# A change to a kernel

A Trainium2 kernel in Tile. Each change is traced through the code before it is run; then its result is given, and at the end why.

## The inputs

From the reference program:

~~~python
D_MODEL = 2048
BATCH = 1
SEQ = 256
DEPTH = 1
CHUNK = 64
SWA_Q_HEADS = 16
SWA_KV_HEADS = 4
SWA_HEAD_DIM = 64
SWA_GROUP = SWA_Q_HEADS // SWA_KV_HEADS
WINDOW = 128
WINDOW_CHUNKS = WINDOW // CHUNK
BAND = (WINDOW_CHUNKS + 1) * CHUNK
SWA_Q_W = SWA_Q_HEADS * SWA_HEAD_DIM
SWA_KV_W = SWA_KV_HEADS * SWA_HEAD_DIM
GDN_HEADS = 8
GDN_HEAD_DIM = 128
GDN_W = GDN_HEADS * GDN_HEAD_DIM
CONV_WIDTH = 4
IN_SIZES = (SWA_Q_W, SWA_KV_W, SWA_KV_W, GDN_W, GDN_W, GDN_W, GDN_W,
            GDN_HEADS, GDN_HEADS, D_MODEL, D_MODEL)
IN_WIDTH = sum(IN_SIZES)
N_GROUPS = 4
EXPERTS_PER_GROUP = 8
N_EXPERTS = N_GROUPS * EXPERTS_PER_GROUP
TOP_K = 2
EXPERT_FF = 512
DEEPNORM_ALPHA = (2 * DEPTH) ** 0.25
DEEPNORM_BETA = (8 * DEPTH) ** -0.25
LN_EPS = 1e-5
RMS_EPS = 1e-6
NEG_INF = -1e30
kernel_name = 'hybrid_swa_gdn_hier_moe_deepnorm_adaln'
_first_inputs = setup_inputs
_narrow_inputs = setup_inputs
~~~

The reference program's inputs, by name, type and shape:

~~~text
x: float32 [1, 256, 2048]
c: float32 [1, 2048]
w_ada: float32 [1, 2048, 12288]
b_ada: float32 [1, 12288]
w_in: float32 [1, 2048, 9744]
conv_w: float32 [1, 4, 3072]
swa_sinks: float32 [1, 16]
gdn_a_log: float32 [1, 8]
gdn_dt_bias: float32 [1, 8]
gdn_norm_w: float32 [1, 128]
w_proj_a: float32 [1, 1024, 2048]
w_proj_b: float32 [1, 1024, 2048]
w_out: float32 [1, 2048, 2048]
ln1_g: float32 [1, 2048]
ln1_b: float32 [1, 2048]
w_router_group: float32 [1, 2048, 4]
b_router_group: float32 [1, 4]
w_router_expert: float32 [1, 2048, 32]
b_router_expert: float32 [1, 32]
w_gate_up: float32 [1, 32, 2048, 1024]
w_down: float32 [1, 32, 512, 2048]
ln2_g: float32 [1, 2048]
ln2_b: float32 [1, 2048]
~~~

## The kernel

This version passes the check below. Parts that the changes do not touch are left out, as marked.

~~~python
import math
from contextlib import ExitStack
import concourse.bass as bass
import concourse.tile as tile
from concourse import mybir
from concourse.bass import ds
from concourse._compat import with_exitstack
F32 = mybir.dt.float32
F32R = mybir.dt.float32r
AF = mybir.ActivationFunctionType
ALU = mybir.AluOpType
AX = mybir.AxisListType
PSUM = bass.MemoryType.PSUM
P = 128
D = 2048
KT = D // P
S = 256
NT = S // P
CH = 64
HQ = 16
GH = 8
HG = 4
NE = 32
EPG = 8
NGRP = 4
FF = 512
CAP = 64
ALPHA = 2.0 ** 0.25
LN_EPS = 1e-5
RMS_EPS = 1e-6
NW1 = 4
LATE = 6
NW2 = 7
PER = (1.5, 1.5, 1.3, 0.7)
ADA = (0.3, 1.0, 1.0, 0.8, 0.6, 0.3)
_C = {}
# ... lines 37 to 41 left out
CW = _o
_S = {}
# ... lines 44 to 48 left out
SW = _o
@with_exitstack
def tile_block(ctx: ExitStack, tc: tile.TileContext, A: dict, out: bass.AP, dbg=None, upto=99):
    nc = tc.nc
    V, SC, G, T = nc.vector, nc.scalar, nc.gpsimd, nc.tensor
    MUL, ADD, SUB = ALU.mult, ALU.add, ALU.subtract
    cp = ctx.enter_context(tc.tile_pool(name="cp", bufs=1))
    wp = ctx.enter_context(tc.tile_pool(name="wp", bufs=4))
    def wload(src):
        w = wp.tile([P, 2048], F32, tag="w", name="w")
        nc.sync.dma_start(w, src)
        return w
    def dump(name, ap):
        if dbg is not None:
            dbg(name, ap)
    cst = cp.tile([P, CW], F32, name="cst")
    sml = cp.tile([P, SW], F32, name="sml")
    rows = cp.tile([20, 512], F32, name="rows")
    nc.scalar.dma_start(sml, A["small"])
    nc.scalar.dma_start(cst, A["cst"])
    nc.scalar.dma_start(rows[0:4, :], A["b24"][4:8, :])
    nc.scalar.dma_start(rows[4:20, :], A["lnr"])
    def C(n):
        o, w = _C[n]
        return cst[:, o:o + w]
    def SM(n):
        o, w = _S[n]
        return sml[:, o:o + w]
    ident, ones = C("ident"), C("ones")
    epsl = cp.tile([P, 1], F32, name="epsl")
    epsr = cp.tile([P, 1], F32, name="epsr")
    G.memset(epsl, LN_EPS)
    G.memset(epsr, RMS_EPS)
    def ln_stats(src, nm):
        st = cp.tile([P, 4, 6], F32, tag="st", name=f"st{nm}", bufs=2)
        for j in range(4):
            V.bn_stats(st[:, j, :], src[:, j * 512:(j + 1) * 512])
        mv = cp.tile([P, 2], F32, tag="mv", name=f"mv{nm}", bufs=4)
        V.bn_aggr(mv, st)
        rs = cp.tile([P, 1], F32, tag="rs", name=f"rs{nm}", bufs=4)
        SC.activation(rs, mv[:, 1:2], AF.Sqrt, bias=epsl)
        V.reciprocal(rs, rs)
        return mv[:, 0:1], rs
    def ln_affine(dst, src, mu, rs, g, b, cols):
        V.scalar_tensor_tensor(dst[:, cols], src[:, cols], mu, g[:, cols], op0=SUB, op1=MUL)
        V.scalar_tensor_tensor(dst[:, cols], dst[:, cols], rs, b[:, cols], op0=MUL, op1=ADD)
    csil = cp.tile([P, KT], F32, name="csil")
    SC.activation(csil, SM("c"), AF.Silu)
    crep = cp.tile([P, KT, 32], F32, name="crep")
    V.tensor_copy(crep, csil.unsqueeze(2).to_broadcast([P, KT, 32]))
    sh2c = cp.tile([P, KT], F32, name="sh2c")
    sc2c = cp.tile([P, KT], F32, name="sc2c")
    R = "right"
    pre = ExitStack()
    up = ExitStack()
    ps_w = pre.enter_context(tc.tile_pool(name="ps_w", bufs=2, space=PSUM))
    ps_a = pre.enter_context(tc.tile_pool(name="ps_a", bufs=1, space=PSUM))
    ps_g = pre.enter_context(tc.tile_pool(name="ps_g", bufs=5, space=PSUM))
    r1 = pre.enter_context(tc.tile_pool(name="r1", bufs=1, side=R))
    gd = up.enter_context(tc.tile_pool(name="gd", bufs=1, side=R))
    r2 = up.enter_context(tc.tile_pool(name="r2", bufs=1, side=R))
    def pg(nm):
        return ps_g.tile([P, 512], F32, tag="g", name=nm)
    def spread(p, src, q):
        n = src.shape[0]
        T.matmul(p, ident[:n, q:q + 1].to_broadcast([n, p.shape[0]]), src, start=True, stop=True)
    def ada_first():
        pa = ps_a.tile([P, 512], F32, tag="ada", name="ada1")
# ... lines 117 to 121 left out
        for j in range(4):
            T.matmul(pa[32 * j:32 * j + 32, :], ident[:20, j:j + 1].to_broadcast([20, 32]), rows,
                     start=False, stop=True)
        mr = cp.tile([P, 512], F32, tag="mr", name="mr1")
        SC.copy(mr, pa)
        mod_cols(mr, sc1c, 1.0)
    mrs = {}
    def ada_steps(which):
        for i in which:
            acc = r1.tile([P, D], F32, tag="acc", name=f"acc{i}")
# ... lines 132 to 139 left out
            pa = ps_a.tile([P, 512], F32, tag="ada", name=f"ada{i}")
            late = range(KT - LATE, KT) if i == 5 else ()
            for j in range(4):
                T.matmul(pa[32 * j:32 * j + 32, :], ones[:, :32], acc[:, 512 * j:512 * j + 512],
                         start=True, stop=not late)
            for k in late:
                yield
# ... lines 147 to 150 left out
            mr = cp.tile([P, 512], F32, tag="mr2" if i == 2 else "mr", name=f"mr{i}")
            SC.copy(mr, pa)
            mrs[i] = mr
            if i in (0, 3, 4):
                mod_cols(mr, {0: sh1c, 3: sh2c, 4: sc2c}[i], float(i == 4))
            yield
    ada = ada_steps((2, 3, 4, 5))
    def mod_cols(mr, dst, add1):
        p = pg("mc")
        for m in range(4):
            T.transpose(p[:, m * P:(m + 1) * P], mr[:, m * P:(m + 1) * P], ident)
        src = p.rearrange("p (m j r) -> p j m r", m=4, j=4)[:, :, :, 0]
        V.tensor_scalar(dst.rearrange("p (j m) -> p j m", j=4), src, 1.0, float(add1), op0=MUL, op1=ADD)
    uh = r2.tile([P, KT, S], F32R, name="uh")
    ul = r2.tile([P, KT, S], F32R, name="ul")
    sh1c = cp.tile([P, KT], F32, name="sh1c")
    sc1c = cp.tile([P, KT], F32, name="sc1c")
    xT = r1.tile([P, KT, S], F32, tag="M0", name="xT")
    for t in range(NT):
        x0 = wp.tile([P, D], F32, tag="w", name=f"x0{t}")
        nc.sync.dma_start(x0, A["x"][t * P:(t + 1) * P, :])
        mu, rs = ln_stats(x0, f"a{t}")
        V.tensor_scalar(x0, x0, mu, rs, op0=SUB, op1=MUL)
        for kq in range(4):
            p = pg(f"xt{t}{kq}")
            for k in range(4):
                T.transpose(p[:, k * P:(k + 1) * P], x0[:, (4 * kq + k) * P:(4 * kq + k + 1) * P], ident)
            SC.copy(xT[:, 4 * kq:4 * kq + 4, t * P:(t + 1) * P], p.rearrange("p (k s) -> p k s", k=4))
    def fold(add):
        for k in range(KT):
            if add:
# ... lines 182 to 184 left out
                else:
                    V.tensor_scalar(xT[:, k, :], xT[:, k, :], sc1c[:, k:k + 1], sh1c[:, k:k + 1], op0=MUL, op1=ADD)
                SC.copy(uh[:, k, :], xT[:, k, :])
                V.tensor_tensor(ul[:, k, :], xT[:, k, :], uh[:, k, :].bitcast(F32), op=SUB)
            else:
# ... lines 190 to 194 left out
    def split(w, n=1024):
        h = r1.tile([P, n], F32R, tag="wh", name="wh", bufs=3)
        lo = r1.tile([P, n], F32R, tag="wl", name="wl", bufs=2)
        SC.copy(h, w)
        V.tensor_tensor(lo, w, h.bitcast(F32), op=SUB)
        return h, lo
    def mm3(p, a, b, first, last):
        T.matmul(p, a[0], b[0], start=first, stop=False)
        T.matmul(p, a[0], b[1], start=False, stop=False)
        T.matmul(p, a[1], b[0], start=False, stop=last)
    jobs, held = [], {}
    def pieces(todo):
        for m, use in todo:
            st = {}
            def prep(hf, m=m, st=st):
                if hf == 0:
                    st["w"] = wload(A["w_in"][m])
                return split(st["w"][:, hf * 1024:(hf + 1) * 1024])
            def fin(sp, hf, m=m, st=st, use=use):
                h, lo = sp
                if hf == 0:
                    st["p"] = ps_w.tile([P, 512], F32, tag="ws", name=f"ws{m}")
                p = st["p"]
                for k in range(8):
                    kk = slice(k * P, (k + 1) * P)
                    K = 8 * hf + k
                    mm3(p[:, :S], (h[:, kk], lo[:, kk]), (uh[:, K, :], ul[:, K, :]), K == 0, K == KT - 1)
                    if k % 2 and k < 7:
                        yield
                if hf:
                    use(p[:, :S])
            for hf in range(2):
                jobs.append((lambda hf=hf, prep=prep: prep(hf), lambda sp, hf=hf, fin=fin: fin(sp, hf)))
    def run(chain=None, per=1.0, adas=0.0, steps=None, drain=True, split_at=None):
        c = a = 0.0
# ... lines 230 to 233 left out
        for i, (_, fin) in enumerate(todo):
            cur, held["n"] = held["n"], (jobs[i + 1][0]() if i + 1 < len(jobs) else None)
            sub = fin(cur)
            for _ in range(4):
                c += per / 4
                while chain is not None and c >= 1.0:
                    c -= next(chain, None) or 1.0
                a += adas / 4
                while a >= 1.0:
                    next(steps if steps is not None else ada, None)
                    a -= 1.0
                next(sub, None)
            for _ in sub:
                pass
        del jobs[:len(todo)]
        if drain and chain is not None:
            for _ in chain:
                pass
    def hilo(h, lo, src):
        SC.copy(h, src)
        V.tensor_tensor(lo, src, h.bitcast(F32), op=SUB)
    beta = gd.tile([P, NT, GH], F32, name="beta")
    cum = gd.tile([P, NT, GH], F32, name="cum")
    ecum = gd.tile([P, NT, GH], F32, name="ecum")
    kdw = gd.tile([P, NT, GH], F32, name="kdw")
    dec = gd.tile([P, 2 * NT, GH], F32, name="dec")
    def gates():
        gg = gd.tile([P, NT, GH], F32, name="gg")
        baT = gd.tile([16, S], F32, name="baT")
# ... lines 263 to 275 left out
        e1 = gd.tile([P, NT, GH], F32, name="e1")
        d1 = gd.tile([P, NT, GH], F32, name="d1")
        l1 = gd.tile([P, NT, GH], F32, name="l1")
        zz = gd.tile([P, NT, GH], F32, name="zz")
        ea = gd.tile([P, GH], F32, name="ea")
# ... lines 281 to 315 left out
    U = NT * HG
    g0s = [None, None]
    o_t = [None, None]
    def conv_todo(gi):
        g0s[gi] = r2.tile([P, 16, S], F32, tag=f"X{2 - gi}", name=f"G0{gi}")
        def use(m, ps):
            mi = 12 * gi + m
            y = g0s[gi][:, m, :]
            SC.activation(y, ps, AF.Copy, scale=conv[:, mi, 3:4])
            for sft in (1, 2, 3):
                V.scalar_tensor_tensor(y[:, sft:], ps[:, :S - sft], conv[:, mi, 3 - sft:4 - sft], y[:, sft:],
                                       op0=MUL, op1=ADD)
            if m % 4 == 3:
                SC.activation(g0s[gi][:, m - 3:m + 1, :], g0s[gi][:, m - 3:m + 1, :], AF.Silu)
        return [(20 + 12 * gi + m, lambda ps, m=m: use(m, ps)) for m in range(12)]
    def gdn(gi):
        h0 = gi * HG
# ... lines 333 to 335 left out
        g1 = r1.tile([P, 1024 + 7 * 512], F32, tag="G1", name=f"G1{gi}")
        vt = g1[:, 0:1024].rearrange("p (t h d) -> p t h d", t=NT, h=HG)
        b5 = [g1[:, 1024 + 512 * j:1536 + 512 * j] for j in range(7)]
        def u3(ap):
            return ap.rearrange("p (u i) -> p u i", u=U)
        def ub(ap):
            return ap.unsqueeze(1).to_broadcast([P, U, 64])
        nn = gd.tile([P, 2, NT, HG], F32, tag="nn", name=f"nn{gi}")
        rn = gd.tile([P, 2, NT, HG], F32, tag="rn", name=f"rn{gi}", bufs=2)
        scr = gd.tile([P, P], F32, tag="scr", name=f"scr{gi}")
        for t in range(NT):
# ... lines 347 to 354 left out
            yield
        SC.activation(nn, nn, AF.Sqrt, bias=epsr)
        V.reciprocal(rn, nn)
        wj = gd.tile([P, NT, HG], F32, tag="wj", name=f"wj{gi}")
        wk = gd.tile([P, NT, HG], F32, tag="wk", name=f"wk{gi}")
# ... lines 360 to 370 left out
        cg = gd.tile([P, NT, HG], F32, tag="cg", name=f"cg{gi}")
# ... lines 372 to 376 left out
        pr = pg(f"pr{gi}")
# ... lines 378 to 381 left out
        V.tensor_tensor(u3(dg), u3(pr), cgu, op=SUB)
# ... lines 383 to 402 left out
        lev = C("lev").rearrange("p (l i) -> p l i", l=6)
        def each(dst, L, Rr):
            for u in range(U):
                for c in range(2):
                    r = slice(64 * c, 64 * c + 64)
                    T.matmul(u3(dst)[r, u, :], u3(L)[r, u, :], Rr(u)[r, :], start=True, stop=True)
        for l in range(6):
            py = pg(f"py{gi}{l}")
            each(py, BT, (lambda u: C("id64")) if l == 0 else (lambda u: u3(Tm)[:, u, :]))
            V.tensor_tensor(u3(Y), u3(py), ub(lev[:, l, :]), op=MUL)
            yield
            prr = pg(f"prr{gi}{l}")
            each(prr, Y, (lambda u: C("id64")) if l == 0 else (lambda u: u3(Rm)[:, u, :]))
            if l == 0:
                G.tensor_tensor(u3(Tm), ub(C("id64")), u3(Y), op=SUB)
                V.tensor_tensor(u3(Rm), ub(C("id64")), u3(prr), op=SUB)
            else:
                if l < 5:
                    pt = pg(f"ptt{gi}{l}")
                    each(pt, Rm, lambda u: u3(Y)[:, u, :])
                    V.tensor_tensor(Tm, Tm, pt, op=SUB)
                V.tensor_tensor(Rm, Rm, prr, op=SUB)
            yield
        f = lambda ap: ap.rearrange("p (h d) -> p h d", h=HG)
        X, Vn, St = f(b5[0]), f(b5[1]), f(b5[5])
        o = gd.tile([P, NT, HG, P], F32, tag="o", name=f"o{gi}", bufs=2)
        o_t[gi] = o
        for ci in range(2 * NT):
# ... lines 431 to 449 left out
            for h in range(HG):
                T.matmul(p2_[r, h, :], u3(Rm)[r, t * HG + h, :], xs[:, h, :], start=True, stop=True)
            SC.copy(Vn[r], p2_[r])
            yield
            if ci < 2 * NT - 1:
# ... lines 455 to 470 left out
        ssq = gd.tile([P, NT, HG], F32, tag="ssq", name=f"ssq{gi}")
        rq = gd.tile([P, NT, HG], F32, tag="rq", name=f"rq{gi}")
# ... lines 473 to 477 left out
        V.tensor_tensor(ssq, ssq, rq, op=MUL)
        SC.activation(ssq, ssq, AF.Sqrt, bias=epsr, scale=1.0 / 128)
        V.reciprocal(ssq, ssq)
        V.tensor_tensor(ssq, ssq, rq, op=MUL)
# ... lines 482 to 484 left out
    at = {}
    oh, ol = [None, None], [None, None]
    def attn_todo():
        def to(i):
            return lambda ps: SC.copy(a0[:, i, :], ps)
        return [(i, to(i)) for i in range(12)]
    def attn_bias():
        shr1 = gd.tile([P, KT, 32], F32, name="shr1")
        V.tensor_copy(shr1, sh1c.unsqueeze(2).to_broadcast([P, KT, 32]))
        bc = gd.tile([P, 4], F32, name="bc")
        for q in (2, 0, 1):
# ... lines 496 to 503 left out
            bs = gd.tile([P, 512], F32, tag="bs", name=f"bs{q}")
            SC.copy(bs, pb)
            pc = pg(f"qc{q}")
            for m in range(4):
# ... lines 508 to 519 left out
    def attn_soft(kv):
# ... lines 521 to 531 left out
        mx = r2.tile([P, NT, 4], F32, tag="mx", name=f"mx{kv}", bufs=2)
# ... lines 533 to 538 left out
        nm = r2.tile([P, NT, 4], F32, tag="nm", name=f"nm{kv}", bufs=2)
        es = r2.tile([P, NT, 4], F32, tag="es", name=f"es{kv}", bufs=2)
# ... lines 541 to 549 left out
        sm_ = r2.tile([P, NT, 4], F32, tag="sm", name=f"sm{kv}", bufs=2)
        yield
        for h in range(4):
            b, hb = h // 2, h % 2
            for r0, t, src, k0, k1 in ((0, 0, s0[:, h, :], 0, 64), (64, 0, s0[:, h, :], 0, 128),
                                       (0, 1, s1[b][:, hb, :], 0, 192), (64, 1, s1[b][:, hb, :], 64, 256)):
                SC.activation(Pt[r0:r0 + 64, h, t * P + k0:t * P + k1], src[r0:r0 + 64, k0:k1], AF.Exp,
                              bias=nm[r0:r0 + 64, t, h:h + 1], scale=64 ** -0.5,
                              accum_out=sm_[r0:r0 + 64, t, h:h + 1])
# ... lines 559 to 565 left out
        at[kv] = Pt
        yield
    def attn_out(g):
        for h in range(4):
            po = pg(f"po{g}{h}")
            for half in range(2):
# ... lines 572 to 575 left out
                PT = r2.tile([P, 384], F32, tag="PT", name=f"PT{kv}{h}", bufs=2)
                (SC.copy if half else V.tensor_copy)(PT, pt[:, :384])
                yield
                o = po[64 * half:64 * half + 64, :]
# ... lines 580 to 583 left out
    def attn():
        at["P"] = r1.tile([P, 3, 1536], F32, tag="G1", name="attP")
        oo = r1.tile([P, 2, 8, S], F32R, tag="M0", name="oA")
        oh[0], ol[0] = oo[:, 0], oo[:, 1]
        for g in range(2):
            yield from attn_soft(2 * g)
            yield from attn_soft(2 * g + 1)
            yield from attn_out(g)
    def seq(*gens):
        for x in gens:
            yield from x
    a0 = r2.tile([P, KT, S], F32, tag="X1", name="a0")
# ... lines 596 to 605 left out
    szT = gd.tile([P, 8, S], F32, name="szT")
    def tz(j):
        def f(ps):
            SC.copy(szT[:, j, :], ps)
            if j == 7:
                SC.activation(szT, szT, AF.Silu)
        return f
# ... lines 613 to 617 left out
    mga = r2.tile([P, KT, S], F32, tag="X2", name="mga")
    mh = ml = None
    def proj_todo(ab, use):
        late = []
        for m in range(KT):
            st = {}
            def sig(ps, m=m, st=st):
                st["g"] = gd.tile([P, S], F32, tag="gt", name=f"gt{ab}_{m}", bufs=3)
                SC.activation(st["g"], ps, AF.Sigmoid)
            def prep(m=m):
                if m % 2 == 0:
                    wpj[0] = wload(A["w_pab"][8 * ab + m // 2])
                return split(wpj[0][:, (m % 2) * 1024:(m % 2 + 1) * 1024])
            def fin(sp, m=m, st=st):
                h, lo = sp
                p = ps_w.tile([P, 512], F32, tag="ws", name=f"pp{ab}{m}")
                for k in range(8):
                    kk = slice(k * P, (k + 1) * P)
                    mm3(p[:, :S], (h[:, kk], lo[:, kk]), (oh[ab][:, k, :], ol[ab][:, k, :]), k == 0, k == 7)
                    if k % 2 and k < 7:
                        yield
                use(m, p[:, :S], st["g"])
# ... lines 640 to 644 left out
    def use_a(m, p, gt):
        V.tensor_tensor(mga[:, m, :], p, gt, op=MUL)
    def use_b(m, p, gt):
        V.tensor_tensor(gt, p, gt, op=MUL)
        V.tensor_tensor(gt, mga[:, m, :], gt, op=ADD)
        hilo(mh[:, m, :], ml[:, m, :], gt)
    proj_todo(0, use_a)
    run(gdn(1), PER[3], ADA[3])
    def out_b():
        oo = r2.tile([P, 2, 8, S], F32R, tag="X1", name="oB")
        oh[1], ol[1] = oo[:, 0], oo[:, 1]
        for j in range(8):
            p = pg(f"ot{j}")
            for t in range(NT):
                T.transpose(p[:, t * P:(t + 1) * P], o_t[j // HG][:, t, j % HG, :], ident)
            V.scalar_tensor_tensor(szT[:, j, :], p[:, :S], SM("nw"), szT[:, j, :], op0=MUL, op1=MUL)
            hilo(oh[1][:, j, :], ol[1][:, j, :], szT[:, j, :])
            yield
    mh = r1.tile([P, KT, S], F32R, tag="M0", name="mh")
    ml = r1.tile([P, KT, S], F32R, tag="G1", name="ml")
# ... lines 665 to 667 left out
    mo = ctx.enter_context(tc.tile_pool(name="mo", bufs=1, reuse_waits="tile"))
    x = [mo.tile([P, D], F32, name=f"x{t}") for t in range(NT)]
    for t in range(NT):
        nc.sync.dma_start(x[t], A["x"][t * P:(t + 1) * P, :])
    wm1 = ctx.enter_context(tc.tile_pool(name="wm1", bufs=NW1, reuse_waits="tile"))
    rwx = ExitStack()
    rw = rwx.enter_context(tc.tile_pool(name="rw", bufs=1, side=R, reuse_waits="tile"))
    ahead = []
    def load_ahead():
        n = len(ahead)
        w = wm1.tile([P, 2048], F32, tag="w1", name="w1")
        nc.sync.dma_start(w, A["w_gu"][(n % 2) * 8 + n // 2])
        ahead.append(w)
    def out_todo():
        for c in range(4):
            ps = []
            for q in range(4):
                st = {}
                def prep(hf, c=c, q=q, st=st):
                    if hf == 0:
                        st["w"] = wload(A["w_out"][4 * c + q])
                        if q == 3 and c in (0, 1):
                            load_ahead()
                    return split(st["w"][:, hf * 1024:(hf + 1) * 1024])
                def fin(sp, hf, c=c, q=q, ps=ps):
# ... lines 693 to 695 left out
                    for k2 in range(2):
                        k = 4 * q + 2 * hf + k2
                        kk = slice(k2 * 512, (k2 + 1) * 512)
                        for t in range(NT):
                            ts_ = slice(t * P, (t + 1) * P)
                            mm3(ps[t], (mh[:, k, ts_], ml[:, k, ts_]), (h[:, kk], lo[:, kk]), k == 0, k == KT - 1)
                            if 2 * k2 + t < 3:
                                yield
                    if q == 3 and hf == 1:
                        evac(c, ps)
                for hf in range(2):
                    jobs.append((lambda hf=hf, prep=prep: prep(hf), lambda sp, hf=hf, fin=fin: fin(sp, hf)))
    sb = mo.tile([P, NT, 4, 6], F32, name="sb")
    sx = mo.tile([P, NT, 4, 6], F32, name="sx")
    g2b = mo.tile([P, D], F32, name="g2b")
    xh = [mo.tile([P, D], F32, name=f"xh{t}") for t in range(NT)]
    L = mo.tile([P, NT, 36], F32, name="L")
    br = rw.tile([P, 36], F32, name="br")
    ncs = rw.tile([P, 36], F32, name="ncs")
    ws = rw.tile([P, KT, 36], F32, name="ws")
    gc = [rw.tile([P, 512], F32, tag="gc", name=f"gc{c}", bufs=2) for c in range(4)]
    l1 = []
    def g1_row(c):
        p = ps_w.tile([P, 512], F32, tag="ws", name=f"g1{c}")
        spread(p, mrs[2], 32 * c)
        SC.copy(gc[c], p)
    def router_prep():
        wr = SM("wr").rearrange("p (k c) -> p k c", k=KT)
        mod2 = rw.tile([P, KT, 2], F32, name="mod2")
# ... lines 725 to 727 left out
        pb = ps_w.tile([P, 512], F32, tag="ws", name="pbr")
        for k in range(KT):
            T.matmul(pb[:36, 0:2], wr[:, k, :], mod2[:, k, :], start=(k == 0), stop=(k == KT - 1))
        rc = rw.tile([36, 2], F32, name="rcol")
        V.tensor_copy(rc, pb[:36, 0:2])
        pb = ps_w.tile([P, 512], F32, tag="ws", name="pbr2")
# ... lines 734 to 738 left out
    def g2_rows():
        for c in range(4):
            p = ps_w.tile([P, 512], F32, tag="ws", name=f"g2{c}")
            spread(p, mrs[5], 32 * c)
            SC.copy(g2b[:, c * 512:(c + 1) * 512], p)
    def evac(c, ps):
        cs = slice(c * 512, (c + 1) * 512)
        for t in range(NT):
            mt = rw.tile([P, 512], F32, tag="mt", name=f"mt{c}{t}", bufs=2)
# ... lines 748 to 752 left out
        if c == 0:
            for q in (0, 4):
                w = wm1.tile([P, D], F32, tag="w1", name=f"l1{q}")
                nc.sync.dma_start(w, A["lnr"][q:q + 4, :].rearrange("a b -> (a b)").partition_broadcast(P))
                l1.append(w)
        if c == 1:
            while 4 not in mrs:
                next(ada)
            router_prep()
# ... lines 762 to 764 left out
    def both(sv, nm):
        mv = mo.tile([P, NT, 2], F32, name=f"mv{nm}")
        for t in range(NT):
            V.bn_aggr(mv[:, t, :], sv[:, t])
        rs = mo.tile([P, NT, 1], F32, name=f"rs{nm}")
        SC.activation(rs, mv[:, :, 1:2], AF.Sqrt, bias=epsl)
        V.reciprocal(rs, rs)
        return mv, rs
    mv, rs = both(sb, "b")
    pl = ps_w.tile([P, 512], F32, tag="ws", name="pl")
    for c in range(4):
        cs = slice(c * 512, (c + 1) * 512)
        uq = rw.tile([P, 4, S], F32, tag="uq", name=f"uq{c}", bufs=2)
        for t in range(NT):
# ... lines 779 to 782 left out
            for k in range(4):
                T.transpose(p[:, k * P:(k + 1) * P], x[t][:, (4 * c + k) * P:(4 * c + k + 1) * P], ident)
            SC.copy(uq[:, :, t * P:(t + 1) * P], p.rearrange("p (k s) -> p k s", k=4))
        for _ in range(2):
            next(ada, None)
        for k in range(4):
            K = 4 * c + k
            T.matmul(pl[:36, :S], ws[:, K, :], uq[:, k, :], start=(K == 0), stop=(K == KT - 1))
    lt = rw.tile([36, S], F32, name="lt")
    SC.copy(lt, pl[:36, :S])
    pl = ps_w.tile([P, 512], F32, tag="ws", name="plt")
    for t in range(NT):
# ... lines 795 to 801 left out
    nmr = mo.tile([P, NT, 1], F32, name="nmr")
    V.scalar_tensor_tensor(nmr, mv[:, :, 0:1], -1.0, rs, op0=MUL, op1=MUL)
    for t in range(NT):
        SC.activation(xh[t], x[t], AF.Identity, bias=nmr[:, t], scale=rs[:, t])
    for _ in ada:
        pass
    g2_rows()
    rwx.close()
    pre.close()
    dump("L", L.rearrange("p t c -> p (t c)"))
    ps_gu = ctx.enter_context(tc.tile_pool(name="ps_gu", bufs=2, space=PSUM, reuse_waits="tile"))
    ps_d = ctx.enter_context(tc.tile_pool(name="ps_d", bufs=2, space=PSUM, reuse_waits="tile"))
    ps_m = ctx.enter_context(tc.tile_pool(name="ps_m", bufs=2, space=PSUM, reuse_waits="tile"))
    def pm(nm):
        return ps_m.tile([P, 512], F32, tag="m", name=nm)
    mo = ctx.enter_context(tc.tile_pool(name="moe", bufs=1, reuse_waits="tile"))
    def sm_tile(n, nm):
        return mo.tile([P, NT, n], F32, name=nm)
    def b3(ap, n):
        return ap.to_broadcast([P, NT, n])
    def tied_max(src, n, dn, nm):
        mxv = sm_tile(1, f"mv_{nm}")
        V.tensor_reduce(mxv[:, :, 0], src, axis=AX.X, op=ALU.max)
        q = sm_tile(n, f"q_{nm}")
        V.tensor_tensor(q, src, b3(mxv, n), op=ALU.is_equal)
        V.tensor_tensor(q, q, C(dn).unsqueeze(1).to_broadcast([P, NT, n]), op=MUL)
        qm = sm_tile(1, f"qm_{nm}")
        V.tensor_reduce(qm[:, :, 0], q, axis=AX.X, op=ALU.max)
        V.tensor_tensor(q, q, b3(qm, n), op=ALU.is_equal)
        return mxv, q
    def b4(og_):
        return og_.unsqueeze(3).to_broadcast([P, NT, NGRP, 8])
    def by_group(ap):
        return ap.rearrange("p t (g e) -> p t g e", g=NGRP)
    gl = L[:, :, 0:4]
    mg, og = tied_max(gl, 4, "d4", "g")
    tg = sm_tile(NE, "tg")
    for t in range(NT):
        V.tensor_tensor(tg[:, t, :].rearrange("p (g e) -> p g e", g=NGRP),
                        L[:, t, 4:36].rearrange("p (g e) -> p g e", g=NGRP),
                        og[:, t, :].unsqueeze(2).to_broadcast([P, NGRP, 8]), op=MUL)
    el = sm_tile(8, "el")
    V.tensor_reduce(el, tg.rearrange("p t (g e) -> p t e g", g=NGRP), axis=AX.X, op=ADD)
    m1, o1 = tied_max(el, 8, "d8", "1")
    el2 = sm_tile(8, "el2")
    V.scalar_tensor_tensor(el2, o1, -1e30, el, op0=MUL, op1=ADD)
    m2, o2 = tied_max(el2, 8, "d8", "2")
    msk8 = sm_tile(8, "msk8")
    V.tensor_add(msk8, o1, o2)
    msk = sm_tile(NE, "msk")
    comb = sm_tile(NE, "comb")
    def over_groups(dst, src):
        for t in range(NT):
            V.tensor_tensor(dst[:, t, :].rearrange("p (g e) -> p g e", g=NGRP),
                            src[:, t, :].unsqueeze(1).to_broadcast([P, NGRP, 8]),
                            og[:, t, :].unsqueeze(2).to_broadcast([P, NGRP, 8]), op=MUL)
    over_groups(msk, msk8)
    pos = sm_tile(NE, "pos")
    for t in range(NT):
        p = pm(f"rk{t}")
        T.matmul(p[:, :NE], C("lt"), msk[:, t, :], start=True, stop=(t == 0))
        if t:
            T.matmul(p[:, :NE], ones, msk[:, 0, :], start=False, stop=True)
        V.scalar_tensor_tensor(pos[:, t, :], msk[:, t, :], -4096.0, p[:, :NE], op0=MUL, op1=ADD)
    eg = sm_tile(4, "eg")
    sg = sm_tile(1, "sg")
    e2 = sm_tile(1, "e2")
    V.tensor_tensor(eg, gl, b3(mg, 4), op=SUB)
    V.tensor_tensor(e2, m2, m1, op=SUB)
    SC.activation(eg, eg, AF.Exp)
    SC.activation(e2, e2, AF.Exp)
    def weights():
        V.tensor_reduce(sg[:, :, 0], eg, axis=AX.X, op=ADD)
        V.scalar_tensor_tensor(sg, e2, 1.0, sg, op0=ADD, op1=MUL)
        V.reciprocal(sg, sg)
        V.tensor_tensor(e2, e2, sg, op=MUL)
        V.tensor_tensor(o1, o1, b3(sg, 8), op=MUL)
        V.tensor_tensor(o2, o2, b3(e2, 8), op=MUL)
        V.tensor_add(o1, o1, o2)
        over_groups(comb, o1)
    cnt = mo.tile([P, NE], F32, name="cnt")
    cmax = mo.tile([P, 1], mybir.dt.int32, name="cmax")
    cmaxf = mo.tile([P, 1], F32, name="cmaxf")
    def counts():
        p = pm("cnt")
        for t in range(NT):
            T.matmul(p[:, :NE], ones, msk[:, t, :], start=(t == 0), stop=(t == NT - 1))
        V.tensor_copy(cnt, p[:, :NE])
        V.tensor_reduce(cmaxf, cnt, axis=AX.X, op=ALU.max)
        V.tensor_copy(cmax, cmaxf)
    def slots(pr, pos2):
        Gs = []
        for t in range(NT):
            Gt = mo.tile([P, 2, CAP], F32, tag=f"G{t}", name=f"G{pr}_{t}")
            V.tensor_tensor(Gt, pos2[:, t, :].unsqueeze(2).to_broadcast([P, 2, CAP]),
                            C("iom").unsqueeze(1).to_broadcast([P, 2, CAP]), op=ALU.is_equal)
            Gs.append(Gt)
        return Gs
    def back(pr, Gs, comb2):
        GT = mo.tile([P, NT, P], F32, tag="GT", name=f"GT{pr}", bufs=2)
        p = pm(f"gt{pr}")
        for t in range(NT):
            Gw = mo.tile([P, 2, CAP], F32, tag=f"Gw{t}", name=f"Gw{pr}_{t}")
            V.tensor_tensor(Gw, Gs[t], comb2[:, t, :].unsqueeze(2).to_broadcast([P, 2, CAP]), op=MUL)
            T.transpose(p[:, t * P:(t + 1) * P], Gw.rearrange("p e s -> p (e s)"), ident)
        V.tensor_copy(GT, p[:, :S].rearrange("p (t s) -> p t s", t=NT))
        return GT
    def gather(pr, Gs):
        XT = mo.tile([P, KT, P], F32, tag="XT", name=f"XT{pr}")
        for kq in range(4):
            p = pm(f"xg{pr}_{kq}")
            for k in range(4):
                for t in range(NT):
                    T.matmul(p[:, k * P:(k + 1) * P], xh[t][:, (4 * kq + k) * P:(4 * kq + k + 1) * P],
                             Gs[t].rearrange("p e s -> p (e s)"), start=(t == 0), stop=(t == NT - 1))
            for k in range(4):
                K = 4 * kq + k
                SC.activation(XT[:, K, :], p[:, k * P:(k + 1) * P], AF.Identity, bias=sh2c[:, K:K + 1],
                              scale=sc2c[:, K:K + 1])
        return XT
    def gate_up(pr, XT, load):
        pgt = ps_gu.tile([P, 512], F32, tag="g", name=f"pg{pr}")
        pup = ps_gu.tile([P, 512], F32, tag="u", name=f"pu{pr}")
        for kk in range(8):
            we = [load(e, kk) for e in range(2)]
            for k2 in range(2):
                k = 2 * kk + k2
                for hv, dst in ((0, pgt), (1, pup)):
                    for e in range(2):
                        T.matmul(dst[64 * e:64 * e + 64, :], XT[:, k, 64 * e:64 * e + 64],
                                 we[e][:, k2 * 1024 + hv * 512:k2 * 1024 + hv * 512 + 512],
                                 start=(k == 0), stop=(k == KT - 1))
        hs = mo.tile([P, FF], F32, tag="hs", name=f"hs{pr}")
        SC.activation(hs, pgt, AF.Silu)
        V.tensor_tensor(hs, hs, pup, op=MUL)
        return hs
    def down(pr, hs, GT, load):
        p = pm(f"ht{pr}")
        for f in range(4):
            T.transpose(p[:, f * P:(f + 1) * P], hs[:, f * P:(f + 1) * P], ident)
        hT = mo.tile([P, 4, P], F32, tag="hT", name=f"hT{pr}")
        V.tensor_copy(hT, p.rearrange("p (f s) -> p f s", f=4))
        for c in range(4):
            cs = slice(c * 512, (c + 1) * 512)
            we = [load(e, c) for e in range(2)]
            pd = ps_d.tile([P, 512], F32, tag="d", name=f"pd{pr}_{c}")
            for f in range(4):
                for e in range(2):
                    T.matmul(pd[64 * e:64 * e + 64, :], hT[:, f, 64 * e:64 * e + 64],
                             we[e][:, f * 512:(f + 1) * 512], start=(f == 0), stop=(f == 3))
            dn = mo.tile([P, 512], F32, tag="dn", name=f"dn{pr}_{c}", bufs=2)
            V.tensor_tensor(dn, pd, g2b[:, cs], op=MUL)
            for t in range(NT):
                p = pm(f"cb{pr}_{c}{t}")
                T.matmul(p, GT[:, t, :], dn, start=True, stop=True)
                V.tensor_tensor(x[t][:, cs], x[t][:, cs], p, op=ADD)
    wm = ctx.enter_context(tc.tile_pool(name="wm", bufs=NW2, side=R, reuse_waits="tile"))
    nld = [0]
    rings = [1] * 2 + [None] * NW2 + [wload] * 4 + [1] * 2
    def wload2(src):
        j = nld[0] % len(rings)
        nld[0] += 1
        if rings[j] is wload:
            return wload(src)
        if rings[j]:
            w = wm1.tile([P, 2048], F32, tag="w1", name="w1")
        else:
            w = wm.tile([P, 2048], F32, tag="w2", name="w2")
        nc.sync.dma_start(w, src)
        return w
    def gu_load(pr, e, kk):
        if pr == 0 and 2 * kk + e < len(ahead):
            return ahead[2 * kk + e]
        return wload2(A["w_gu"][(2 * pr + e) * 8 + kk])
    def pair(pr):
        return pos[:, :, 2 * pr:2 * pr + 2], comb[:, :, 2 * pr:2 * pr + 2]
    def overflow():
        NU = 3 * (NE // 2)
        ov = mo
        rp = ov.tile([P, NT, 3 * NE], F32, name="ov_pos")
        rc = ov.tile([P, NT, 3 * NE], F32, name="ov_comb")
        need = ov.tile([P, NU], F32, name="ov_need")
        pc = ov.tile([P, NE // 2], F32, name="ov_pc")
        V.tensor_reduce(pc, cnt.rearrange("p (a b) -> p a b", b=2), axis=AX.X, op=ALU.max)
        for r in range(3):
            V.tensor_scalar(rp[:, :, NE * r:NE * (r + 1)], pos, float(CAP * (r + 1)), None, op0=ALU.subtract)
            V.tensor_copy(rc[:, :, NE * r:NE * (r + 1)], comb)
            V.tensor_scalar(need[:, 16 * r:16 * r + 16], pc, float(CAP * (r + 1)), None, op0=ALU.is_gt)
        pf = [ov.tile([P, NU], F32, name=f"ov_pf{j}") for j in range(2)]
        V.tensor_copy(pf[0], need)
        for j in range(6):
            d = 1 << j
            a, b = pf[j % 2], pf[(j + 1) % 2]
            V.tensor_copy(b[:, :d], a[:, :d])
            V.tensor_tensor(b[:, d:], a[:, d:], a[:, :NU - d], op=ALU.add)
        incl, eq = pf[0], pf[1]
        nn = ov.tile([P, 1], mybir.dt.int32, name="ov_n")
        V.tensor_copy(nn, incl[:, NU - 1:NU])
        V.tensor_tensor(incl, incl, need, op=ALU.subtract)
        pid = C("pid")
        V.tensor_scalar(eq, incl, pid, None, op0=ALU.is_equal)
        V.tensor_tensor(eq, eq, need, op=ALU.mult)
        V.tensor_tensor(eq, eq, C("iota")[:, :NU], op=ALU.mult)
        col = ov.tile([P, 32], F32, name="ov_col")
        V.tensor_reduce(col[:, 0:1], eq, axis=AX.X, op=ALU.add)
        V.tensor_copy(col[:, 1:32], col[:, 0:1].to_broadcast([P, 31]))
        p = pm("ov_row")
        T.matmul(p[:32, :P], col, ident, start=True, stop=True)
        lu = ov.tile([32, P], F32, name="ov_lu")
        lp = ov.tile([32, P], F32, name="ov_lp")
        lui = ov.tile([32, P], mybir.dt.int32, name="ov_lui")
        lpi = ov.tile([32, P], mybir.dt.int32, name="ov_lpi")
        V.tensor_copy(lu, p[:32, :P])
        V.tensor_scalar(lp, lu, 16.0, -16.0, op0=ALU.is_ge, op1=ALU.mult)
        V.tensor_add(lp, lp, lu)
        V.tensor_scalar(lu, lp, 16.0, -16.0, op0=ALU.is_ge, op1=ALU.mult)
        V.tensor_add(lp, lp, lu)
        V.tensor_copy(lui, p[:32, :P])
        V.tensor_copy(lpi, lp)
        n = nc.values_load(nn[0:1, 0:1], min_val=0, max_val=NU)
        with tc.For_i(0, n, 1) as i:
            u = nc.values_load(lui[0:1, ds(i, 1)], engines=[mybir.EngineType.DVE], min_val=0, max_val=NU - 1)
            q = nc.values_load(lpi[0:1, ds(i, 1)], engines=[mybir.EngineType.SP], min_val=0, max_val=NE // 2 - 1)
            p2_ = ov.tile([P, NT, 2], F32, name="ov_p2")
            c2_ = ov.tile([P, NT, 2], F32, name="ov_c2")
            V.tensor_copy(p2_, rp[:, :, ds(u * 2, 2)])
            V.tensor_copy(c2_, rc[:, :, ds(u * 2, 2)])
            Gs = slots("ov", p2_)
            XT = gather("ov", Gs)
            GT = back("ov", Gs, c2_)
            hs = gate_up("ov", XT, lambda e, kk: wload2(
                A["w_gu"][ds(q * 16 + (e * 8 + kk), 1)].rearrange("o p f -> (o p) f")))
            down("ov", hs, GT, lambda e, f: wload2(
                A["w_dn"][ds(q * 8 + (e * 4 + f), 1)].rearrange("o p f -> (o p) f")))
    NP = NE // 2
    OVP = 8
    nxt = None
    for pr in range(NP):
        if pr == OVP:
            mxc = nc.values_load(cmax[0:1, 0:1], min_val=0, max_val=S)
            with tc.If(mxc > CAP):
                overflow()
        if nxt is None:
            Gs = slots(pr, pair(pr)[0])
            XT = gather(pr, Gs)
            if pr == 0:
                weights()
                counts()
                for t in range(NT):
                    SC.activation(x[t], x[t], AF.Copy, scale=ALPHA)
            GT = back(pr, Gs, pair(pr)[1])
        else:
            XT, GT = nxt
        hs = gate_up(pr, XT, lambda e, kk: gu_load(pr, e, kk))
        nxt = None
        if pr + 1 not in (OVP, NP):
            Gs = slots(pr + 1, pair(pr + 1)[0])
            XT1 = gather(pr + 1, Gs)
            nxt = (XT1, back(pr + 1, Gs, pair(pr + 1)[1]))
        down(pr, hs, GT, lambda e, f: wload2(A["w_dn"][(2 * pr + e) * 4 + f]))
    l2g, l2b = [wp.tile([P, D], F32, tag="w", name=f"l2{n}") for n in "gb"]
    for dst, q in ((l2g, 12), (l2b, 16)):
        for c in range(4):
            p = pm(f"l2{q + c}")
            spread(p, rows, q + c)
            SC.copy(dst[:, c * 512:(c + 1) * 512], p)
    st = [ln_stats(x[t], f"d{t}") for t in range(NT)]
    nb = cp.tile([P, 1], F32, name="nb")
    V.tensor_tensor(nb, st[1][0], st[1][1], op=MUL)
    V.tensor_scalar(nb, nb, -1.0, None, op0=MUL)
    for t, hf in ((1, 0), (0, 0), (0, 1), (1, 1)):
        hc = slice(hf * 1024, (hf + 1) * 1024)
        if (t, hf) == (1, 0):
            SC.activation(x[t][:, hc], x[t][:, hc], AF.Identity, bias=nb, scale=st[t][1])
            G.tensor_tensor(x[t][:, hc], x[t][:, hc], l2g[:, hc], op=MUL)
            G.tensor_tensor(x[t][:, hc], x[t][:, hc], l2b[:, hc], op=ADD)
        else:
            ln_affine(x[t], x[t], *st[t], l2g, l2b, hc)
        nc.sync.dma_start(out[t * P:(t + 1) * P, hc], x[t][:, hc])
def _consts():
    import numpy as np
    a = np.zeros((P, CW), np.float32)
    def put(n, v):
        o, w = _C[n]
        a[:v.shape[0], o:o + w] = v
    j = np.arange(P)[:, None]
    i = np.arange(P)[None, :]
    same = (j // CH) == (i // CH)
    put("ident", j == i)
    put("cum", same & (j <= i))
    put("sell", same & (j % CH == CH - 1))
    put("selc", np.concatenate([np.broadcast_to(j == CH - 1, (P, P)), np.broadcast_to(j == 2 * CH - 1, (P, P))], 1))
    put("lt", j < i)
    put("ones", np.ones((P, P)))
    jj = j % CH
    ii = np.arange(CH)[None, :]
    put("strict", jj < ii)
    put("incl", jj <= ii)
    put("id64", jj == ii)
    lev = []
    for l in range(6):
        s = 1 << l
        lev.append((jj // (2 * s) == ii // (2 * s)) & ((jj // s) % 2 == 1) & ((ii // s) % 2 == 0))
    put("lev", np.concatenate(lev, 1))
    put("iota", np.broadcast_to(np.arange(CAP)[None, :], (P, CAP)))
    put("iom", np.broadcast_to(np.arange(CAP)[None, :] - 4096.0, (P, CAP)))
    put("d4", np.broadcast_to(4.0 - np.arange(4)[None, :], (P, 4)))
    put("d8", np.broadcast_to(8.0 - np.arange(8)[None, :], (P, 8)))
    put("pid", j)
    return a
def pack(inp):
    import numpy as np
    g = {k: np.asarray(v) for k, v in inp.items()}
    r = {"cst": _consts()}
    r["x"] = g["x"].reshape(S, D)
    r["w_ada"] = g["w_ada"].reshape(D, 6 * D)
    r["b24"] = g["b_ada"].reshape(24, 512)
    order = []
    for gg in range(2):
        for i in range(4):
            order += [8 * gg + i, 8 * gg + 4 + i]
    hperm = np.concatenate([np.arange(h * 64, h * 64 + 64) for h in order])
    cols = [hperm, np.arange(1024, 1536), np.arange(4608, 5632)]
    cperm = []
    for gi in range(2):
        for part in range(3):
            cperm.append(np.arange(part * 1024 + gi * 512, part * 1024 + gi * 512 + 512))
    cperm = np.concatenate(cperm)
    cols += [1536 + cperm, np.arange(5648, 9744)]
    cols = np.concatenate(cols)
    w = g["w_in"].reshape(D, -1)
    r["w_in"] = w[:, cols].reshape(KT, P, 76, P).transpose(2, 1, 0, 3).reshape(76, P, D)
    sm = np.zeros((P, SW), np.float32)
    def put(n, v):
        o, wd = _S[n]
        sm[:, o:o + wd] = v
    put("c", g["c"].reshape(KT, P).T)
    put("conv", g["conv_w"].reshape(4, -1)[:, cperm].reshape(4, 24, P).transpose(2, 1, 0).reshape(P, 96))
    put("sink", np.broadcast_to(g["swa_sinks"].reshape(1, 16), (P, 16)))
    put("alog", np.broadcast_to(g["gdn_a_log"].reshape(1, 8), (P, 8)))
    put("dt", np.broadcast_to(g["gdn_dt_bias"].reshape(1, 8), (P, 8)))
    put("nw", g["gdn_norm_w"].reshape(P, 1))
    br = np.concatenate([g["b_router_group"].reshape(1, 4), g["b_router_expert"].reshape(1, 32)], 1)
    put("br", np.broadcast_to(br, (P, 36)))
    wr = np.concatenate([g["w_router_group"].reshape(D, 4), g["w_router_expert"].reshape(D, 32)], 1)
    put("wr", wr.reshape(KT, P, 36).transpose(1, 0, 2).reshape(P, -1))
    put("wba", w[:, 5632:5648].reshape(KT, P, 16).transpose(1, 0, 2).reshape(P, -1))
    r["small"] = sm
    pab = []
    for n, perm in (("w_proj_a", hperm), ("w_proj_b", np.arange(1024))):
# ... lines 1152 to 1155 left out
    r["lnr"] = np.concatenate([g[n].reshape(4, 512) for n in ("ln1_g", "ln1_b", "ln2_g", "ln2_b")], 0)
    r["w_gu"] = g["w_gate_up"].reshape(NE, 8, 2, P, 2 * FF).transpose(0, 1, 3, 2, 4).reshape(NE * 8, P, D)
    r["w_dn"] = g["w_down"].reshape(NE, 4, P, 4, 512).transpose(0, 3, 2, 1, 4).reshape(NE * 4, P, D)
    return {k: np.ascontiguousarray(v) for k, v in r.items()}
def kernel(**inputs):
# ... lines 1161 to 1166 left out
    aps = {k: nc.dram_tensor(f"in_{k}", v.shape, _mybir.dt.from_np(v.dtype), kind="ExternalInput").ap()
           for k, v in arrays.items()}
    o = nc.dram_tensor("out_0", (S, D), F32, kind="ExternalOutput").ap()
    with _tile.TileContext(nc) as tc:
        tile_block(tc, aps, o)
    r = _run(nc, [{f"in_{k}": v for k, v in arrays.items()}], core_ids=[0])
    return r.results[0]["out_0"].reshape(1, S, D)
~~~

## The check

Each version is built for the chip and then run in the instruction-level simulator with its race detector on. The run must end, and the outputs must be finite and agree with the reference within bounds. A version can fail by a data race, a semaphore race, a deadlock, NaN or inf, wrong values, a read of memory that it has not written, or a refusal by the build. The simulator fills memory that was never written with NaN and refuses most reads of bytes that still belong to an earlier tile. Tile gives a tile its slot at its first write; tiles of one tag take their slots in the order in which the code first writes them, while other ready work may be reordered; a deadlock over slots is found when the kernel is built.

## Change 1, to the kernel above

~~~diff
--- before.py
+++ after.py
@@ -1033,14 +1033,17 @@
                 A["w_gu"][ds(q * 16 + (e * 8 + kk), 1)].rearrange("o p f -> (o p) f")))
             down("ov", hs, GT, lambda e, f: wload2(
                 A["w_dn"][ds(q * 8 + (e * 4 + f), 1)].rearrange("o p f -> (o p) f")))
+    def last_rows():
+        l2 = [wp.tile([P, D], F32, tag="w", name=f"l2{n}") for n in "gb"]
+        for dst, q in zip(l2, (12, 16)):
+            for c in range(4):
+                p = pm(f"l2{q + c}")
+                spread(p, rows, q + c)
+                SC.copy(dst[:, c * 512:(c + 1) * 512], p)
+        return l2
     NP = NE // 2
-    OVP = 8
     nxt = None
     for pr in range(NP):
-        if pr == OVP:
-            mxc = nc.values_load(cmax[0:1, 0:1], min_val=0, max_val=S)
-            with tc.If(mxc > CAP):
-                overflow()
         if nxt is None:
             Gs = slots(pr, pair(pr)[0])
             XT = gather(pr, Gs)
@@ -1054,17 +1057,16 @@
             XT, GT = nxt
         hs = gate_up(pr, XT, lambda e, kk: gu_load(pr, e, kk))
         nxt = None
-        if pr + 1 not in (OVP, NP):
+        if pr + 1 < NP:
             Gs = slots(pr + 1, pair(pr + 1)[0])
             XT1 = gather(pr + 1, Gs)
             nxt = (XT1, back(pr + 1, Gs, pair(pr + 1)[1]))
+        if pr == NP - 1:
+            l2g, l2b = last_rows()
         down(pr, hs, GT, lambda e, f: wload2(A["w_dn"][(2 * pr + e) * 4 + f]))
-    l2g, l2b = [wp.tile([P, D], F32, tag="w", name=f"l2{n}") for n in "gb"]
-    for dst, q in ((l2g, 12), (l2b, 16)):
-        for c in range(4):
-            p = pm(f"l2{q + c}")
-            spread(p, rows, q + c)
-            SC.copy(dst[:, c * 512:(c + 1) * 512], p)
+    mxc = nc.values_load(cmax[0:1, 0:1], min_val=0, max_val=S)
+    with tc.If(mxc > CAP):
+        overflow()
     st = [ln_stats(x[t], f"d{t}") for t in range(NT)]
     nb = cp.tile([P, 1], F32, name="nb")
     V.tensor_tensor(nb, st[1][0], st[1][1], op=MUL)
~~~

### Trace

1. The hunks, in order.
- Hunk 1a adds `last_rows()`: two `[P, D]` tiles in pool `wp`, tag "w" (4 buffers), 8 `pm` tiles (tag "m", 2 banks), `spread` on TensorE, `SC.copy` to SBUF.
- Hunk 1b drops `OVP = 8` and the `values_load` / `tc.If` / `overflow()` before pair 8.
- Hunk 2a changes the prefetch condition to `pr + 1 < NP`, so pair 8 is now prefetched during pair 7 (tags G0, G1, XT, Gw, GT, and "m").
- Hunk 2b calls `last_rows()` at `pr == 15`, between `gate_up` and `down`.
- Hunk 2c removes the old l2 block and puts `values_load` and `tc.If(mxc > CAP): overflow()` after the loop, before `ln_stats`.

2. Names and operands. `last_rows` returns the list `l2`, and `l2g, l2b = last_rows()` binds both in `tile_block` on the trip `pr = 15`, which always runs. `OVP` had two uses, and both are gone. `spread(p, rows, q + c)` uses n = 20, `ident[:20, q:q+1]`, and a `[20, 512]` moving operand. The output is 512 fp32 columns, one 2 KiB bank. q + c runs 12..15 for g and 16..19 for b. `rows[4:20]` holds `lnr` in the order ln1_g, ln1_b, ln2_g, ln2_b, so rows 12..15 are ln2_g and 16..19 are ln2_b. ScalarE may read PSUM and write SBUF. All four 512-column slices of each tile are written before the tail reads them, so no part of either tile is left unfilled.

3. PSUM tag "m" in `last_rows`. At pr = 15 nothing is prefetched, so the preceding "m" tiles are those of `back(15)`, made during pair 14, and of `down(14)`; each has its evacuation in the code ahead of this point. The eight new tiles each get one matmul and one copy. Tile 3 takes a bank once tile 1's copy has been done, and so on up to tile 8. Then `ht15` follows. No new tile is held while another is requested beyond two. `start=True` clears the bits of the bank, and no other group is open in it. `pgt`/`pup` and `pd` have their own banks: 4 + 2 + 2 = 8. Closed.

4. Slots of tag "w". The question: l2g and l2b now stay live through `down(15)` and the whole overflow, so can `wload` still find slots among 4? The number of `wload2` calls before each point decides it. `ahead` holds 2 tiles (`load_ahead` at c = 0 and 1), so pair 0 makes 14 + 8 = 22 calls and each other pair 24. Before `down(15)`: 16 * 24 - 2 - 8 = 374. `rings` has 2 + 7 + 4 + 2 = 15 entries. 374 mod 15 = 14, so the eight loads of `down(15)` fall on j = 14, 0, 1, 2, 3, 4, 5, 6: three from `wm1`, five from `wm`, none from `wp`. `down(15)` therefore does not compete at all.

5. The overflow body is traced once, starting at call 382, j = 7. Its 24 loads take j = 7..14, then 0..14, then 0. The `wload` entries j = 9..12 are body loads 2, 3, 4, 5 and 17, 18, 19, 20.
- In `gate_up`, loads (2,3) are the pair kk = 1 and (4,5) are kk = 2. Two slots are free: 2 and 3 take them, and 4 and 5 wait for kk = 1's matmuls.
- Those matmuls need XT and loads 2 and 3 only, all earlier in the code.
- In `down`, the pairs are (16,17), (18,19), (20,21). 17 and 18 take the two slots, 19 waits for c = 0's matmuls, which need 16 and 17, and 20 waits for 18 to be released by c = 1, which needs 18 and 19.
- No pair ever needs more than two "w" tiles together.

6. Step 5 depends on a slot being any free one rather than the next in rotation; strict rotation would hand the body's third "w" load l2g's slot, whose release comes after the If. Tile allocates slots from a free pool and gives a tile its slot at first write, so l2g's occupied slot is passed over. On that account no cycle arises. The back edge has a drain and all-engine barriers, so the second trip's loads 2 and 3 reuse slots whose readers have finished. Loads queued on SP wait for matmuls placed ahead of them.

7. Prefetch at pr = 7. `gather(8)` writes the one XT slot after `gate_up(7)` has read it, in code order; `back(8)` takes the second GT buffer while `down(7)` reads the first. Pair 6 to 7 has exactly this shape: one XT reader earlier, two GT tiles live. `down(7)` then releases GT7 before `back(9)` needs a slot. At pr = 8, `nxt` is set, so `XT, GT = nxt`. Nothing is dropped or computed twice.

8. Tags at the moved overflow. At pr = 15, `nxt` is None afterwards, so XT, GT, G0, G1, hs and hT have no pending reader after `down(15)`. The overflow's XT, Gs and hs thus find free slots. The ov_* tiles have their own names in the "moe" pool, as before; which `mo` is bound is unchanged. The SBUF sum does not grow, since l2g and l2b sit in existing "w" slots.

9. Data read by the late overflow. `cmax` and `cnt` come from `counts()` and `comb` from `weights()`, both at pr = 0; `pos`, `xh`, `g2b`, `sh2c` and `sc2c` are named tiles with bufs = 1 and no later tile of their tag. The printed tail writes none of these. The old call site also read them after pair 0, so the values are equal.

10. Result order. `down` adds into `x[t]`, and the ALPHA scale is applied at pr = 0, ahead of every add. Moving the overflow's adds behind pairs 8..15 only changes fp32 summation order. `ln_stats(x[t])` comes after the If in code, and Tile orders that read after the adds whether or not the branch runs. This keeps the late tokens' contribution inside the final norm.

11. Removed waits. The old If at pair 8 split the loop; the order that the data needs is carried by the tile dependencies without its block boundary. The new If sits between `down(15)` and the tail, and l2g and l2b, written before it, are read by V and G after it. Tile generates those semaphores. The lines left out (`kernel` and others) bear on none of this.

12. Weighing. The riskiest access is the overflow's `wload` with only two "w" slots left; it closes on `we = [load(e, kk) for e in range(2)]`, which needs at most two at once, with free-pool slots. Values, banks and lifetimes hold. The remaining doubt is how slots held across the If and loop behave. The forecast is a pass.

Verdict before the run: it passes the check (chance of passing: 85 in 100).

### Result

The version deadlocked.

~~~text
DeadlockException: Deadlock detected!
Tile w_13504 (needed by I-13322, BassTileConditionalBlock from kernel.py::1068) is waiting for a slot of tag 'w' (without tag= or offset=, a tile's tag is its name) of pool 'wp' (bufs=4); only 2 of that tag's slots are held (by l2b_13192, l2g_13191), but this control-flow block can't start until as many are free as its body uses.
If the tiles on a line above must be live at the same time, raise bufs= for their tag or give some of them another tag.
  line 1172, in kernel: with _tile.TileContext(nc) as tc:
~~~

## Trying a fix

The message names block I-13322, the conditional from line 1068, which contains `overflow()`. Its tile w_13504 has tag 'w' of pool 'wp', bufs=4. Tiles l2b_13192 and l2g_13191 hold two slots from `last_rows()` until the tail, behind the block. The body starts at call 382, so rings entries 9 to 12 turn eight of its 24 loads into `wload`, enough to use all four slots. The block wants these free before it starts; only two can be. Steps 5 and 6 counted two loads live at once, but not this entry condition. Calling `last_rows()` before the moved `overflow()` set it off. A repair must keep the body off tag 'w'. Filtering `rings` before the If does so, keeps both moves and allocates nothing new; raising bufs would cost SBUF whose room is not printed.

~~~diff
--- before.py
+++ after.py
@@ -1065,4 +1065,5 @@
             l2g, l2b = last_rows()
         down(pr, hs, GT, lambda e, f: wload2(A["w_dn"][(2 * pr + e) * 4 + f]))
+    rings[:] = [r for r in rings if r is not wload]
     mxc = nc.values_load(cmax[0:1, 0:1], min_val=0, max_val=S)
     with tc.If(mxc > CAP):
~~~

The filtered list has 11 entries, and 382 mod 11 is 8, so the 24 body loads make nine "w1" and fifteen "w2" tiles and no "w" tile. Pools of 4 and 7 slots are empty after `down(15)`, and each load pair needs two at most. The two PSUM banks of tag "m" are also released by then. No space is added. The remaining risk is another resource held across the block that this deadlock hid, which seems small. Chance of passing: 88 in 100.

The patched version passed the check.

The run confirms that the build no longer deadlocks and that the outputs agree; the patched version was not run on a chip. The patch cures the fault: no load of the overflow body takes a "w" slot. The try's sentence that a repair "must keep the body off tag 'w'" is too strong, since the message itself also offers more buffers or another tag for some of the tiles. Both moves of the change stay. It gives up the body's use of `wp`, so its loads share 11 slots. No other printed place needs the same mend.

## Why change 1 failed

The case turns on the rule that the message states: a control-flow block "can't start until as many are free as its body uses". Slots are thus claimed for the block as a unit, before its first load. A tile written before the block and last read behind it, by work that depends on what the block writes, can never give its slot back in time.

The overflow lambdas called `wload2` in the passing kernel too. What protected them was that `l2g` and `l2b` were written after the loop, while the If stood before pair 8, so no "w" tile had to outlive the block.

On a chip. The build stops while the instructions are being ordered, so no program exists and nothing reaches a chip.

The trace in hindsight. Steps 5 and 6 went wrong. Step 4 asked the right question, whether `wload` can still find slots with `l2g` and `l2b` live. Its 374 calls recount correctly, as do step 5's ring positions.

Step 5 then concluded "No pair ever needs more than two "w" tiles together", and step 6, from an occupied slot being "passed over", that "no cycle arises". Both assume slots taken and returned load by load, with the If already started. Eight body loads through a 4-slot tag, with two of its slots held across `tc.If`, were the printed warning.

Step 8 checked XT, GT, G0, G1, hs and hT for a pending reader at the If, but not "w", the one tag the body takes slots from that had one. Step 11 looked only at semaphores for the new If, not at the slots that it waits for. Step 12 repeated the count of two at once, wrongly held that the lifetimes close, named the doubt about slots held across the If and still ruled for a pass.

To carry over. When a change makes a tile live across a Tile control-flow block such as an `If` whose body uses only new tiles of that tile's tag, count the slots its tag has left at entry against the slots of that tag that the whole body uses (never more than `bufs`), not against what each step of the body needs at once.
